# A change to a kernel

A Trainium2 kernel in raw Bass. Each change is traced through the code before it is run; then its result is given, and at the end why.

## The inputs

From the reference program:

~~~python
D_MODEL = 1024
BATCH = 1
SEQ = 128
DEPTH = 2
DEC_BATCH = 1
DEC_SEQ = 256
PAST_LEN = 128
GRID_W = 64
CHUNK = 128
Q_BLOCK = 128
EPS = 1e-6
H_SSD = 8
P_SSD = 64
D_SSD = H_SSD * P_SSD
G_SSD = 2
N_SSD = 64
CONV_W = 5
CONV_DIM = D_SSD + 2 * G_SSD * N_SSD
SSD_PROJ = D_SSD + CONV_DIM + 2 * H_SSD
H_RET = 4
DK_RET = 64
DV_RET = 64
D_RET = H_RET * DV_RET
RET_PROJ = 2 * H_RET * DK_RET + 2 * H_RET * DV_RET
H_MLA = 4
Q_RANK = 256
KV_RANK = 128
NOPE_DIM = 64
ROPE_DIM = 32
V_DIM = 64
D_MLA = H_MLA * V_DIM
MLA_PROJ = Q_RANK + KV_RANK + ROPE_DIM
ROPE_BASE = 10000.0
D_MIX = D_SSD + D_RET + D_MLA
D_IN = SSD_PROJ + RET_PROJ + MLA_PROJ
D_FF = -(-8 * D_MODEL // (3 * 256)) * 256
kernel_name = 'hybrid_ssd_retention_mla_diffusion_step'
~~~

The reference program's inputs, by name, type and shape:

~~~text
x_prompt: float32 [1, 128, 1024]
x_sample: float32 [1, 256, 1024]
c: float32 [1, 1024]
state_ssd: float32 [1, 2, 2, 8, 64, 64]
state_ret: float32 [1, 2, 2, 4, 64, 64]
cache_mla_ckv: float32 [1, 2, 128, 128]
cache_mla_krope: float32 [1, 2, 128, 32]
c_ctx: float32 [1024]
w_ada: float32 [2, 1024, 6144]
b_ada: float32 [2, 6144]
norm1_w: float32 [2, 1024]
w_in: float32 [2, 1024, 2736]
ssd_conv_w: float32 [2, 5, 768]
ssd_conv_b: float32 [2, 768]
ssd_dt_bias: float32 [2, 2, 8]
ssd_A_log: float32 [2, 2, 8]
ssd_D: float32 [2, 8]
ssd_norm_w: float32 [2, 512]
ret_decay_logit: float32 [2, 2, 4]
ret_gn_w: float32 [2, 256]
mla_q_norm_w: float32 [2, 256]
mla_w_uq: float32 [2, 256, 384]
mla_kv_norm_w: float32 [2, 128]
mla_w_ukv: float32 [2, 128, 512]
w_out: float32 [2, 1024, 1024]
norm2_w: float32 [2, 1024]
ffn_w1: float32 [2, 1024, 5632]
ffn_w2: float32 [2, 2816, 1024]
final_norm_w: float32 [1024]
~~~

## The kernel

This version passes the check below. Parts that the changes do not touch are left out, as marked.

~~~python
from contextlib import ExitStack
import numpy as np
import concourse.bass as bass
from concourse import mybir
F32 = mybir.dt.float32
F32R = mybir.dt.float32r
BF16 = mybir.dt.bfloat16
ALU = mybir.AluOpType
ACT = mybir.ActivationFunctionType
AX_X = mybir.AxisListType.X
P = 128
D = 1024
KD = D // P
DEPTH = 2
CTX, LAT = 128, 256
T = CTX + LAT
NCH = T // P
# ... lines 18 to 30 left out
BLK = KD * 2 * P
# ... lines 32 to 39 left out
TURNS = 5
CW = 32
# ... lines 42 to 53 left out
(K_ID, K_ONE, K_EPS, K_BADA, K_FN, K_COND, K_N1, K_SUM, EARLY) = columns(P, P, 1, DEPTH * 48, KD, 2 * KD, DEPTH * KD, 2)
# ... lines 55 to 63 left out
def program(nc, x_d, const_d, small_d, win_d, wdt_d, wout_d, wf1_d, wf2_d, wada0_d, wada_d, y_d, sssd_d, sret_d, ckv_d, kr_d):
    with ExitStack() as ctx:
# ... lines 66 to 75 left out
        ada0_in = [sem(f"ada0_in{m}") for m in range(KD)]
        const_in = sem("const_in")
# ... lines 78 to 95 left out
        ada_used = sem("ada_used")
        ada_out = sem("ada_out")
        ada_tr = sem("ada_tr")
        mod_ready = sem("mod_ready")
        zeroed = sem("zeroed")
        cond_ready = sem("cond_ready")
# ... lines 102 to 139 left out
        tr_ps = sem("tr_ps")
        tr_ready = sem("tr_ready")
        vte_ready = sem("vte_ready")
# ... lines 143 to 204 left out
        stage_in, ada_in = (stage_in0, stage_in1), (ada_in0, ada_in1, ada_in2, ada_in3)
# ... lines 206 to 210 left out
        stage = sb("stage", [P, 2, BLK])
# ... lines 212 to 216 left out
        cond = sb("cond", [P, KD, CW])
# ... lines 218 to 226 left out
        ps = ctx.enter_context(nc.psum_tensor("ps", [P, 8, 512], F32))
# ... lines 228 to 235 left out
        with ExitStack() as region:
            u = sb("u", [P, 16, T], F32, region)
            bt = sb("bt", [P, NCH, P], F32, region)
# ... lines 239 to 254 left out
            with ExitStack() as part:
                v = sb("v", [P, 6, CONVT], F32, part)
                xt = sb("xt", [P, NCH, 512], F32, part)
# ... lines 258 to 269 left out
            q_sq = (sout[:].rearrange("p d n -> p (d n)")[:, 0:T], bt[:].rearrange("p c n -> p (c n)"))
            lat_sq = ((upad[:, 4, 2:2 + CTX], 0, CTX), (rout[:], CTX, T))
            kvt, qr = xt, (ew[:, :, 0:2, :], stm)
            rp = ew[:, :, 2:4, :]
            vtr = [stm[:, b].rearrange("p g i -> p (g i)") for b in range(2)]
            ry, ry2 = (xt[:].rearrange("p c n -> p (c n)")[:, b * 2 * T:(b + 1) * 2 * T]
# ... lines 276 to 295 left out
        def cc(k, n=P):
            return const[:, k:k + n]
# ... lines 298 to 303 left out
        ident, ones = cc(K_ID), cc(K_ONE)
        tri = (cc(K_U), cc(K_L))
        after = (cc(K_SL), cc(K_SU))
        eps = cc(K_EPS, 1)
# ... lines 308 to 310 left out
        def bank(n):
            return 2 * ((n + 1) % 2)
        streams = ((0, 0, CTX), (1, CTX, T))
        block = ctx.enter_context(nc.Block())
        @block.sync
        def _(sp):
            def load_ada(p, k, w=1):
                for half in range(w):
                    b = k * w + half
                    sp.wait_ge(ada_used, p * KD + b + 1)
                    sp.dma_start(adas[:, b % 4, :], wada_d[(p - 2) * KD + b]).then_inc(ada_in[b % 4], 16)
            def load_w(L, n, src, width=BLK, i=0, per=0):
                j = slot(L, n)
                sp.wait_ge(w_split, i * per + (L * NB + n + 1))
                sp.dma_start(stage[:, j, 0:width], src).then_inc(stage_in[j], 16)
            def load_dt(L):
                if L:
                    sp.wait_ge(hid_lo_ready, L * KF)
                sp.dma_start(dt_stage, wdt_d[L]).then_inc(dt_in, 16)
            def load_win(L, n):
# ... lines 331 to 337 stand in the diff
                load_win(L, 1)
                if L == 0:
                    sp.wait_ge(ada0_in[4], 16)
                    sp.dma_start(small[:], small_d[0]).then_inc(small_in, 16)
                    sp.wait_ge(ada0_in[6], 16)
                    sp.dma_start(const[:, EARLY:CONSTW], const_d[:, EARLY:CONSTW]).then_inc(rest_in, 16)
                for k in ADA_BESIDE[0]:
                    load_ada(L * 6 + 2, k)
                for n in range(2, N_WIN):
                    load_win(L, n)
                    for k in ADA_BESIDE.get(n - 1, ()):
                        load_ada(L * 6 + 2, k)
                    if n == 7:
                        sp.wait_ge(ssd_state, L * 3 + 1)
                        sp.dma_start(sssd_d[L], sout[:].rearrange("p a b -> p (a b)")).then_inc(stored, 16)
                for i in range(2):
                    load_w(L, N_WIN + i, wout_d[L * N_WOUT + i])
                for k in range(KD):
                    load_ada(L * 6 + 3, k, 2)
                sp.wait_ge(ret_state, L * 4 + 2)
                sp.dma_start(sret_d[L], rout[:]).then_inc(stored, 16)
                sp.wait_ge(ck_ready, L * 3 + 3)
                sp.dma_start(ckv_d[L], ck[:, 0:CTX]).then_inc(stored, 16)
                sp.dma_start(kr_d[L], u[KR0:KR0 + ROPE, U_KR, 0:CTX]).then_inc(stored, 16)
# ... lines 362 to 368 left out
                if L + 1 < DEPTH:
                    sp.wait_ge(fact2, L * 2 + 2)
                    sp.dma_start(small[:], small_d[L + 1]).then_inc(small_in, 16)
                with sp.Fori(1, L * 2 + (N_F1 // 2 - 4)) as i:
                    load_up(i)
                for t in range(3 - 2 * L):
                    load_up(t + L * 2 + N_F1 // 2 - 4)
                    sp.wait_ge(rstd_ready, L * RSTD + 6)
# ... lines 377 to 379 left out
                with sp.Fori(0, N_F2 // 2) as i:
                    for j in range(2):
                        load_w(L, DOWN + j, wf2_d[L * N_F2 + i * 2 + j], F2BLK, i, 2)
            for k in range(0, KD, 2):
                sp.wait_ge(y_ready, k + 2)
                sp.dma_start(y_d[:, k:k + 2, :], sq[:, k:k + 2, :]).then_inc(stored, 16)
            sp.wait_ge(stored, 16 * (4 * DEPTH + KD // 2))
        @block.tensor
        def _(pe):
# ... lines 389 to 408 left out
            def ada_block(p, k, w=1):
                for half in range(w):
                    b = k * w + half
                    pe.wait_ge(ada_in[b % 4], p * 32 + 16 * (b // 4) - 48)
                    for j in range(4):
                        last = mm(ps[j * CW:(j + 1) * CW, 4, half * 256:half * 256 + 256], cond[:, k, :],
                                  adas[:, b % 4, j * 256:(j + 1) * 256], start=(b == 0), stop=(b == w * KD - 1))
                    last.then_inc(ada_used, 1)
            def ada_turn(turn, w=1, bank=4):
                pe.wait_ge(ada_out, turn + 1)
                for i in range(2 * w):
                    last = tp(ps[:, bank, i * P:(i + 1) * P], adac[:, i * P:(i + 1) * P], ident)
                last.then_inc(ada_tr, 1)
            def sum_squares(summed, total, squared, newest):
                pe.wait_ge(sq_summed, summed)
                mm(ps[:, 7, 0:T], ones, total, start=True, stop=False)
                pe.wait_ge(sq_ready, squared)
                mm(ps[:, 7, 0:T], ones, newest, start=False, stop=True).then_inc(ms_ready, 1)
            pe.sem_inc(w_used, 2)
            pe.sem_inc(ada_used, 4)
            pe.sem_inc(ada_tr, 1)
            def dt_tile(L, k, width):
                pe.wait_ge(h_ready, L * 16 + k + 1)
                last = split_mm(ps[0:16, 6, 0:width], (dthi[:, k * 16:k * 16 + 16], dtlo[:, k * 16:k * 16 + 16]),
                                hk(k, width), k, KD)
                if k == KD - 1:
                    last.then_inc(dt_used, 1)
            def win_tile(L, n, k, width):
                for s in range(2):
                    last = split_mm(ps[:, bank(n) + s, 0:width], wtile(slot(L, n), 2 * k + s), hk(k, width), k, KD)
                if k == KD - 1:
                    last.then_inc(w_used, 1)
            def win_block(L, n, beside=None):
                if n >= 2:
# ... lines 443 to 453 stand in the diff
                    pe.wait_ge(ada0_rows, m - 1)
                pe.wait_ge(ada0_in[m], 16)
                for k in range(KD):
                    j = k % 4
                    last = mm(ps[j * CW:(j + 1) * CW, 4, half], cond[:, k, :], ada0[m][:, k, :], start=(k < 4), stop=(k >= 4))
                    if k == 3:
                        last.then_inc(ada_used, 1)
                last.then_inc(ada_used, 1)
            def ada0_sum(m):
                pe.wait_ge(ada0_rows, m + 1)
                if m == 1:
                    pe.wait_ge(rstd_ready, 2)
                for p in range(2):
                    last = mm(ps[:, 5 + m % 2 * 2, 4 * m + 2 * p:4 * m + 2 * p + 2],
                              adac[:, m % 2 * 256 + p * P:m % 2 * 256 + p * P + P],
                              const[:, K_SUM:K_SUM + 2], start=True, stop=True)
                last.then_inc(ada0_tr, 1)
            def turn_dt(L):
                pe.wait_ge(dt_taken, L + 1)
                for c in range(NCH):
                    last = tp(ps[:, 5, c * 16:c * 16 + 16], nt[0:16, 0, c * P:c * P + P], const[0:16, K_ID:K_ID + 16])
                last.then_inc(dt_tr, 1)
            for m in range(2):
                ada0_chunk(m)
                ada0_sum(m)
            for m in range(KD):
                if m + 2 < KD:
                    ada0_chunk(m + 2)
                if m >= 4:
                    if m == 4:
                        w_ready(0, 1)
                    win_tile(0, 1, m - 4, T)
                if m + 2 < KD:
                    ada0_sum(m + 2)
                if m == 0:
                    pe.wait_ge(dt_split, 1)
                    w_ready(0, 0)
                dt_tile(0, m, T)
                win_tile(0, 0, m, T)
            win_tile(0, 1, 4, T)
            turn_dt(0)
            for k in range(5, KD):
                win_tile(0, 1, k, T)
            for L in range(DEPTH):
                if L:
                    pe.wait_ge(dt_split, L + 1)
                    w_ready(L, 0)
                    for k in range(KD):
                        dt_tile(L, k, TB)
                        win_tile(L, 0, k, TB)
                        if k == 4:
                            sum_squares(L * 12, ny[:, 1, :], L * 16, nv[:, 1, :])
                    pe.wait_ge(mod_ready, L * TURNS + 2)
                    win_block(L, 1)
                    turn_dt(L)
                for k in range(4):
                    ada_block(L * 6 + 2, k)
                win_block(L, 2)
                pe.wait_ge(rest_in, 16)
                pe.wait_ge(loga_ready, L * 2 + 2)
                for d in range(2):
                    mm(ps[:, 5, d * 24:d * 24 + 24], tri[d], loga[:, :, d, :], start=True, stop=True)
                    mm(ps[:, 5, 48 + d * 24:72 + d * 24], after[d], loga[:, :, d, :], start=True, stop=True)
                for c, d in STATE_JOBS[2:]:
                    last = mm(ps[d * 64:d * 64 + 64, 5, 96:96 + HS], ones[:, 0:64], loga[:, c, d, :],
# ... lines 519 to 522 left out
                        b, i0 = 6 + c // 2, (c % 2) * 256 + d * P
                        rows = loga_wide[:, (2 * c + d) * HS:(2 * c + d) * HS + 32]
                        for r in range(0, P, 32):
                            last = mm(ps[r:r + 32, b, i0:i0 + P], rows, tri[d], start=True, stop=True)
                last.then_inc(cumt_ps, 1)
                win_block(L, 3)
                pe.wait_ge(v_ready, L * 6 + 4)
                pe.wait_ge(cum_ready, L * 3 + 3)
                pe.wait_ge(cumt_rest, L + 1)
                def turn_values(c, bank):
                    for t in range(4):
                        last = tp(ps[:, bank, t * P:t * P + P], v[:, t, CS[c]:CS[c] + P], ident)
                    last.then_inc(tr_ps, 1)
                turn_values(0, 6)
                turn_values(1, 7)
                win_block(L, 4)
                pe.wait_ge(u_raw if L else u_ready, 4)
                turn_values(2, 0)
                for k in range(4, KD):
                    ada_block(L * 6 + 2, k)
                pe.wait_ge(v_ready, L * 6 + 6)
# ... lines 544 to 551 stand in the diff
                    for g in range(2):
# ... lines 553 to 558 stand in the diff
                    for m in range(2):
                        mm(ps[:, 2, 0:T], ones, q_sq[m], start=(m == 0), stop=(m == 1))
                    for part_sq, t0, t1 in lat_sq:
                        last = mm(ps[:, 3, t0:t1], ones, part_sq, start=True, stop=True)
                    last.then_inc(ms_ready, 1)
                pe.wait_ge(cumt_ready, L * 2 + 2)
                pe.wait_ge(sel_ready, 1)
                pe.wait_ge(mod_ready, L * TURNS + 3)
                for c in range(NCH):
                    for g in range(2):
                        q = 2 * c + g
                        rows = slice(g * 64, g * 64 + 64)
                        if q:
                            pe.wait_ge(stm_ready, L * 12 + 2 * q)
                        mm(ps[:, 7, 0:P], v[rows, 4, CS[c]:CS[c] + P], v[rows, 5, CS[c]:CS[c] + P],
                           start=True, stop=True).then_inc(score_ps, 1)
                        pe.wait_ge(seg_ready if q else ssd_state, L * 6 + q if q else L * 3 + 1)
                        if q >= 3:
                            pe.wait_ge(ec_ready, L * 8 + 2 * (q - 2))
                        for hh in range(HSG):
                            h = g * HSG + hh
# ... lines 580 to 603 left out
                        for pair in range(2):
                            heads = (2 * pair, 2 * pair + 1)
                            outs = [ps[o:o + 64, 4, (2 * g + pair) * P:(2 * g + pair) * P + P] for o in (0, 64)]
                            for hh, out in zip(heads, outs):
                                h = g * HSG + hh
                                last = mm(out, xt[:, c, h * 64:h * 64 + 64], ew[:, q % 2, hh, :], start=True, stop=(c == 0))
# ... lines 610 to 645 left out
                    last.then_inc(ry_ps, 1)
                hrow = slice(0, NOPE + ROPE)
                perm = const[hrow, K_PERM:K_PERM + NOPE + ROPE]
                def query(h):
                    if h >= 2:
                        pe.wait_ge(q_taken, L * HM + h - 1)
                    for k in range(2):
                        c0 = C_UQ + k * 384 + h * 96
                        last = mm(ps[0:96, h % 2, 0:T], small[:, c0:c0 + 96], u[:, U_MQ + k, :],
                                  start=(k == 0), stop=(k == 1))
                    last.then_inc(q_ps, 1)
                ret_states((0, 1))
                pe.wait_ge(qn_ready, L * 2 + 2)
                query(0)
                query(1)
                ret_states((2, 3))
                pe.wait_ge(ssd_y, L * 3 + 3)
                ada_block(L * 6 + 3, 0, 2)
                ada_block(L * 6 + 3, 1, 2)
                pe.wait_ge(u_ready, L * N_WIN + N_WIN)
                ret_scores(0)
# ... lines 667 to 678 stand in the diff
                    last = mm(ps[hrow, 5 + h // 2, (h % 2) * LAT:(h % 2) * LAT + LAT], perm, qh[hrow, h, CTX:T],
                              start=True, stop=True)
                    if h % 2:
# ... lines 682 to 697 stand in the diff
                last.then_inc(mu_ps, 1)
                wv = small[:, C_UKV + 256:C_UKV + 512]
                pe.wait_ge(rstd_ready, L * RSTD + 4)
                for kt in range(4):
                    if kt == 1:
                        pe.wait_ge(k_ready, L * HM + 2)
                    if kt >= 2:
# ... lines 705 to 711 stand in the diff
                pe.wait_ge(gsq_ready, L * 4 + 4)
                for m in range(2):
                    last = mm(ps[:, 5 + m, 0:T], cc(K_BD), ry2[:, m, :], start=True, stop=True)
                last.then_inc(ms_ready, 1)
                pe.wait_ge(kh_rope, L + 1)
                pe.wait_ge(k_ready, L * HM + HM)
                pe.wait_ge(vm_ready, L * 4 + 4)
                def wout_tile(half, m, b):
                    n = N_WIN + 2 * half + m // 4
                    if m % 4 == 0:
                        w_ready(L, n)
                    for k in range(KW2):
                        last = split_mm(ps[:, b, 0:T], wtile(slot(L, n), (m % 4) * KW2 + k), mix_t[half * KW2 + k], k, KW2)
                    last.then_inc(w_used if m % 4 == 3 else wo_ps, 1)
                def keys(c):
                    return (0, 1) if c == 0 else (CTX, 3)
                for i in range(NATT + 3):
                    if i == 1:
                        ada_turn(L * TURNS + 2, 2)
                    if i < NATT:
                        c, h = ATT[i]
# ... lines 733 to 758 left out
                    if 0 <= i - 2 < KD:
# ... lines 760 to 762 left out
                        if m == 1:
                            pe.wait_ge(mod_ready, L * TURNS + 4)
# ... lines 765 to 804 left out
                for t in range(3 - 2 * L):
                    p, turn = t + L * 6 + 5, t + L * TURNS + 3
                    for j in range(2):
                        for k in range(4 * j, 4 * j + 4):
                            if k == 0:
                                pe.wait_ge(ada_out, turn)
                            ada_block(p, k)
                        ffn_up(t + L * 2 + N_F1 // 2 - 4, j)
                    pe.wait_ge(mod_ready, turn + 1)
                    ada_turn(turn, bank=5)
# ... lines 815 to 834 left out
        def _(act):
            f = nc.scalar.activation
            def split_hi(L, n, width=BLK, i=0, per=0):
                g = L * NB + n
                act.wait_ge(w_used, i * per + (g + 1))
                act.wait_ge(stage_in[g % 2], i * (8 * per) + 16 * (g // 2 + 1))
                f(whi[:, g % 2, 0:width], stage[:, g % 2, 0:width], ACT.Copy).then_inc(w_hi, 1)
            def split_dt(L):
                act.wait_ge(dt_in, L * 16 + 16)
                act.wait_ge(dt_used, L)
                f(dthi[:], dt_stage, ACT.Copy).then_inc(dt_hi, 1)
# ... lines 846 to 854 left out
            def shifts_high(b):
                f(h_hi[:, :, T:TB], modl[:, b:b + KD, :], ACT.Copy).then_inc(shift_hi, 1)
            def scaled_high(k, a):
                for st, t0, t1 in streams:
                    last = f(h_hi[:, k, t0:t1], x[:, k, t0:t1], ACT.Copy, scale=modl[:, a + k, st:st + 1])
                last.then_inc(h_hi_ready, 1)
            def ffn_tile(L, i, j, width):
                split_hi(L, FFN + j + 2, width, i, 2)
                act.wait_ge(up_raw, L * N_F1 + i * 2 + (j + 3))
                gate = (ny, nt)[j][:, 0, :]
                for st, t0, t1 in streams:
                    last = f(gate[:, t0:t1], gate[:, t0:t1], ACT.Silu, bias=shifted[:, j, 0, st:st + 1])
                last.then_inc(silu_ready, 1)
                act.wait_ge(hid_ready, L * N_F1 + i * 2 + (j + 1))
                f(hid_hi[:, bass.ds(i * 2 + j, 1), :], (ny, nt)[j][:, 1:2, :], ACT.Copy).then_inc(hid_hi_ready, 1)
            def mix_high(L, k, src):
                if k < 6:
                    act.wait_ge(mix_src, L * 6 + k + 1)
                f(mix_t[k][0], src, ACT.Copy).then_inc(mix_hi, 1)
            def use_exp_and_ln():
# ... lines 875 to 889 stand in the diff
            split_dt(0)
            for m in range(KD):
                act.wait_ge(hn_ready, m + 1)
                f(h_hi[:, m, 0:T], sq[:, m, :], ACT.Copy).then_inc(h_hi_ready, 1)
                if m == 1:
                    split_hi(0, 1)
            for L in range(DEPTH):
                if L:
                    rstd(L * RSTD + 1, ps[:, 7:8, 0:T], 1, 1.0 / D)
                def silu_channels(t):
                    act.wait_ge(conv_ready, L * 6 + t + 1)
                    f(v[:, t, :], v[:, t, :], ACT.Silu, bias=sc(C_CB + t)).then_inc(v_ready, 1)
                def split_next(n):
                    if n < N_WIN - 1:
                        split_hi(L, n + 2)
                def copy_out(n):
                    act.wait_ge(w_used, n + 3)
                    b = bank(n)
                    if n < 3:
                        f(upad[:, 2 * n:2 * n + 2, 2:2 + CTX], ps[:, b:b + 2, 0:CTX], ACT.Copy)
                        last = f(upad[:, 2 * n:2 * n + 2, LATC + 2:LATC + 2 + LAT], ps[:, b:b + 2, CTX:T], ACT.Copy)
                    else:
                        last = f(u[:, 2 * n - 6:2 * n - 4, :], ps[:, b:b + 2, 0:T], ACT.Copy)
                    last.then_inc(u_ready, 1)
                def add_shift(n):
                    act.wait_ge(u_raw, n + 1)
                    for a in range(2):
                        for st, t0, t1 in streams:
# ... lines 918 to 924 left out
                def win_out(n):
                    (add_shift if L else copy_out)(n)
                def first_taps(t):
                    act.wait_ge(u_ready, L * N_WIN + t // 2 + 1)
                    for a in (t, t + 1):
                        f(v[:, a, :], upad[:, a, 0:CONVT], ACT.Copy, scale=sc(C_CW + a)).then_inc(tap_ready, 1)
                act.wait_ge(small_in, L * 16 + 16)
                if L == 0:
                    win_out(0)
                    split_next(0)
                else:
                    split_next(0)
                    win_out(0)
                    first_taps(0)
                    split_next(1)
                f(expa[:], sc(C_ALOG, 16), ACT.Exp).then_inc(exps_ready, 1)
                act.wait_ge(abs_ready, L + 1)
                f(sps[:], spp[:], ACT.Exp, scale=-1.0).then_inc(exps_ready, 1)
                if L == 0:
                    first_taps(0)
                    split_next(1)
                win_out(1)
                first_taps(2)
                act.wait_ge(cum_ps, L + 1)
                f(cum[:].rearrange("p d c h -> p (d c h)"), ps[:, 5, 0:48], ACT.Copy).then_inc(cum_ready, 1)
                f(tedt[:].rearrange("p d c h -> p (d c h)"), ps[:, 5, 48:96], ACT.Exp).then_inc(cum_ready, 1)
                f(cd[:], ps[:, 5, 96:96 + HS], ACT.Exp).then_inc(cum_ready, 1)
                act.wait_ge(cumt_ps, L + 1)
                f(cumt[:], cum_rows, ACT.Copy).then_inc(cumt_hi, 1)
                win_out(2)
                split_next(2)
                for t in range(4):
                    silu_channels(t)
                first_taps(4)
                win_out(3)
                split_next(3)
                for c in range(2):
                    act.wait_ge(tr_ps, L * 4 + c + 1)
                    f(xt[:, c, :], ps[:, 6 + c, :], ACT.Copy).then_inc(tr_ready, 1)
                for t in range(4, 6):
                    silu_channels(t)
                use_exp_and_ln()
                act.wait_ge(v_ready, L * 6 + 6)
                for g in range(2):
                    rows = slice(g * 64, g * 64 + 64)
                    for half in range(2):
                        f(cstack[half * 64:half * 64 + 64, g, :], v[rows, 5, CS[1]:CS[1] + LAT], ACT.Copy).then_inc(cc_ready, 1)
                act.wait_ge(tr_ps, L * 4 + 3)
                f(xt[:, 2, :], ps[:, 0, :], ACT.Copy).then_inc(tr_ready, 1)
                act.wait_ge(tr_ps, L * 4 + 4)
                f(bt[:].rearrange("p c n -> p (c n)"), ps[:, 5, P:P + T], ACT.Copy).then_inc(tr_ready, 1)
                for c in range(NCH):
                    for g in range(2):
                        q = 2 * c + g
                        if c:
                            act.wait_ge(row_ps, L * 6 + q + 1)
                            act.wait_ge(y_ps, L * 6 + q)
                            for d in range(2):
                                half = slice(d * 64, d * 64 + 64)
                                f(ec[half, g].rearrange("p h i -> p (h i)"), ps[half, 5 + d, :], ACT.Exp).then_inc(ec_ready, 1)
                        split_next(4 + q)
                        act.wait_ge(seg_ready, L * 6 + q + 1)
                        w = ew[:, q % 2].rearrange("p h i -> p (h i)")
                        f(w, w, ACT.Exp).then_inc(e_ready, 1)
                        win_out(4 + q)
                        if q == 3:
                            act.wait_ge(u_ready, L * N_WIN + 8)
                            act.wait_ge(stored, L * 64 + 16)
                            for m in range(2):
                                f(q_sq[m], u[:, U_MQ + m, :], ACT.Square)
                            for part_sq, t0, t1 in lat_sq:
                                f(part_sq, u[:, U_CKV, t0:t1], ACT.Square).then_inc(gsq_ready, 1)
                        if q == 4:
                            act.wait_ge(ms_ready, L * RSTD + 2)
# ... lines 999 to 1003 left out
                        if q == 5:
                            for cr in range(NCH - 1):
                                act.wait_ge(kv_ps, L * 3 + cr + 1)
                                f(kvt[:, cr, :], ps[:, 5 + cr, :], ACT.Copy).then_inc(kv_ready, 1)
                            win_out(10)
                            act.wait_ge(y_ps, L * 6 + 6)
                            act.wait_ge(kv_ps, L * 3 + NCH)
                            f(kvt[:, NCH - 1, :], ps[:, 5 + NCH - 1, :], ACT.Copy).then_inc(kv_ready, 1)
                        if q == 0:
                            act.wait_ge(rest_in, 16)
                            for d in range(2):
                                for r in range(HR):
                                    f(rmt[d][:, r % 2, r // 2, :], cc((K_PF, K_PB)[d]), ACT.Exp,
                                      scale=lg[:, d * HR + r:d * HR + r + 1])
                                for m in range(2):
                                    f(rq[d][:, m, :], cc((K_IP, K_IB)[d]), ACT.Exp,
                                      scale=lg[:, 8 + 2 * m + d:9 + 2 * m + d])
                                f(ter[:, d, :], lg[:, d * HR:d * HR + HR], ACT.Exp, scale=cc(K_PC + d, 1))
# ... lines 1022 to 1025 left out
                f(u[:, U_Z:U_Z + 4, :], u[:, U_Z:U_Z + 4, :], ACT.Silu).then_inc(gates_ready, 1)
                def take_query(h):
                    act.wait_ge(q_ps, L * HM + h + 1)
                    f(qh[0:96, h, :], ps[0:96, h % 2, 0:T], ACT.Copy).then_inc(q_taken, 1)
# ... lines 1030 to 1032 left out
                f(u[:, U_G:U_G + 2, :], u[:, U_G:U_G + 2, :], ACT.Silu).then_inc(gates_ready, 1)
                use_exp_and_ln()
                rrow = slice(KR0, KR0 + ROPE)
                f(ck[:, P:2 * P], sc(C_CKV, P), ACT.Copy).then_inc(ck_ready, 1)
                f(kr[rrow, 0:CTX], u[rrow, U_KR, 0:CTX], ACT.Copy).then_inc(kr_ready, 1)
                f(kr[rrow, CTX:2 * P], small[rrow, C_KR:C_KR + P], ACT.Copy).then_inc(kr_ready, 1)
# ... lines 1039 to 1047 left out
                for h in range(HM):
                    act.wait_ge(k_ps, L * 2 + h // 2 + 1)
                    f(kh[0:64, h, :], ps[h % 2 * 64:h % 2 * 64 + 64, 2 + h // 2, 0:512], ACT.Copy).then_inc(k_ready, 1)
                for kt in range(4):
                    act.wait_ge(vm_ps, L * 4 + kt + 1)
                    f(vm[:, kt, :], ps[:, 2 if kt % 2 else 7, 0:256], ACT.Copy).then_inc(vm_ready, 1)
# ... lines 1054 to 1059 left out
                for i in range(NATT + 2):
# ... lines 1061 to 1067 left out
                    if i >= 2:
# ... lines 1069 to 1073 left out
                        f(pt[:, a % 2, 0:nk * P], ps[:, 2 + a % 2, 0:nk * P], ACT.Copy).then_inc(pt_ready, 1)
# ... lines 1075 to 1095 left out
                nc.scalar.preload_act_table(ACT.Silu)
# ... lines 1097 to 1108 left out
                use_exp_and_ln()
# ... lines 1110 to 1124 left out
        def _(dve):
# ... lines 1126 to 1131 left out
            def split_lo(L, n, width=BLK, i=0, per=0):
                g = L * NB + n
                dve.wait_ge(w_hi, i * per + (g + 1))
                tt(wlo[:, g % 2, 0:width], stage[:, g % 2, 0:width], whi[:, g % 2, 0:width].bitcast(F32), ALU.subtract)\
# ... lines 1136 to 1139 left out
            def ada_rows(p, w=1):
                dve.wait_ge(ada_used, p * KD + w * KD + 4)
                nc.vector.tensor_copy(adac[:, 0:w * 256], ps[:, 4, 0:w * 256]).then_inc(ada_out, 1)
            def ada_mod(turn, p, w=1, bank=4):
                dve.wait_ge(ada_tr, turn + 1)
                for half in range(w):
                    for st in range(2):
                        t0 = (p + half) * PART_TILES
                        last = nc.vector.tensor_tensor(
                            mod[:, bass.ds(t0, PART_TILES), st].rearrange("p (j i) -> p j i", j=4),
                            ps[:, bank, half * 256:half * 256 + 256].rearrange("p (i j w) -> p j i w", i=2, j=4)[:, :, :, st],
                            const[:, bass.ds(t0 + K_BADA, PART_TILES)].rearrange("p (j i) -> p j i", j=4), ALU.add)
                last.then_inc(mod_ready, 1)
# ... lines 1153 to 1175 left out
            def residual(L, bank, m, gate):
                for s, (t0, t1) in enumerate(((0, CTX), (CTX, T))):
                    xm = x[:, m:m + 1, t0:t1] if isinstance(m, int) else x[:, bass.ds(m, 1), t0:t1]
                    gm = modl[:, gate + m, s:s + 1] if isinstance(m, int) else modl[:, bass.ds(m + gate, 1), s]
                    last = stt(xm, ps[:, bank:bank + 1, t0:t1], gm, xm, ALU.mult, ALU.add)
                last.then_inc(x_ready, 1)
            def wout_residual(L, half, m, bank):
# ... lines 1183 to 1186 left out
                residual(L, bank, m, 16)
            def mixer_gates(L):
                dve.wait_ge(mod_ready, L * TURNS + 3)
# ... lines 1190 to 1193 left out
            nc.vector.memset(cond[:], 0.0).then_inc(zeroed, 1)
            nc.vector.memset(upad[:], 0.0).then_inc(zeroed, 1)
            dve.wait_ge(const_in, 16)
# ... lines 1197 to 1213 left out
            def normed(m):
                tt(sq[:, m, :], x[:, m, :], nv[:, 0, :], ALU.mult)
            def modulated(m):
                dve.wait_ge(ada0_tr, m + 1)
                step(tt(modl[:, bass.ds(m, 2, step=8), :],
                        ps[:, 5 + m % 2 * 2, 4 * m:4 * m + 4].rearrange("p (a s) -> p a s", a=2),
                        const[:, bass.ds(K_BADA + m, 2, step=8)].unsqueeze(2).to_broadcast([P, 2, 2]), ALU.add))
                step(stt(modl[:, 8 + m, :], modl[:, 8 + m, :], 1.0, cc(K_N1 + m, 1).to_broadcast([P, 2]), ALU.add, ALU.mult))
                for st, t0, t1 in streams:
                    last = ts(sq[:, m, t0:t1], sq[:, m, t0:t1], modl[:, 8 + m, st:st + 1], modl[:, m, st:st + 1],
                              ALU.mult, ALU.add)
                last.then_inc(hn_ready, 1)
            def normed_low(m):
                dve.wait_ge(h_hi_ready, m + 1)
                tt(h_lo[:, m, 0:T], sq[:, m, :], h_hi[:, m, 0:T].bitcast(F32), ALU.subtract).then_inc(h_ready, 1)
            split_lo(0, 0)
            ada0_taken(0)
            rstd(1, ps[:, 7:8, 0:T], 1, 1.0 / D)
            normed(0)
            for m in range(KD):
                modulated(m)
                if m == 0:
                    ada0_taken(1)
                    split_dt(0)
                if m == 3:
                    split_lo(0, 1)
                if m < KD - 1:
                    normed(m + 1)
                normed_low(m)
                if m + 2 < KD:
                    ada0_taken(m + 2)
            dve.wait_ge(rest_in, 16)
            nc.vector.tensor_copy(sel[:], cc(K_SEL, HS)).then_inc(sel_ready, 1)
            for L in range(DEPTH):
                if L:
                    split_lo(L, 1)
                    rstd(L * RSTD + 1, ps[:, 7:8, 0:T], 1, 1.0 / D)
                def evac(n):
                    dve.wait_ge(w_used, L * NB + n + 3)
                    if n >= 2:
                        dve.wait_ge(u_ready, L * N_WIN + n - 1)
                    b = bank(n)
                    shifted_from(n % 2, b)
                    if n < 3:
                        tt(upad[:, 2 * n:2 * n + 2, 2:2 + CTX], ps[:, b:b + 2, 0:CTX], over(nv[:, 0, 0:CTX], 2), ALU.mult)
                        last = tt(upad[:, 2 * n:2 * n + 2, LATC + 2:LATC + 2 + LAT], ps[:, b:b + 2, CTX:T],
                                  over(nv[:, 0, CTX:T], 2), ALU.mult)
                    else:
                        last = tt(u[:, 2 * n - 6:2 * n - 4, :], ps[:, b:b + 2, 0:T], over(nv[:, 0, :], 2), ALU.mult)
# ... lines 1263 to 1315 left out
                    dt_biased()
                    split_lo(L, 3)
                    step_sizes()
                conv_pair(2)
                if L:
                    evac(2)
                dve.wait_ge(cumt_hi, L + 1)
                rest = ny[:].rearrange("p a t -> p (a t)")
                tt(rest, cum_rows, cumt[:], ALU.subtract).then_inc(cumt_rest, 1)
                dve.wait_ge(cumt_rest, L + 1)
                low = slice(CUMR[1], P)
                nc.vector.tensor_copy(cumt[low, :], rest[low]).then_inc(cumt_ready, 1)
                dve.wait_ge(cumt_ready, L * 2 + 1)
                low = slice(CUMR[2], P)
                tt(cumt[low, :], rest[low], cumt[low, :], ALU.subtract).then_inc(cumt_ready, 1)
                split_lo(L, 4)
                conv_pair(4)
                if L:
                    evac(3)
                dve.wait_ge(cum_ready, L * 3 + 3)
                for d in range(2):
                    tt(tedt[:, d], tedt[:, d], dts[:, 0:48].rearrange("p (c d h) -> p d c h", c=NCH, d=2)[:, d],
                       ALU.mult).then_inc(tedt_ready, 1)
                split_lo(L, 5)
                h8 = "p (h n) -> p h n"
                dve.wait_ge(h0_copied, L + 1)
                for d, half in enumerate(halves):
# ... lines 1343 to 1351 stand in the diff
                    tt(enter[1 - d][half], enter[1 - d][half], ps[half, 4, :], ALU.add).then_inc(ssd_state, 1)
                def skip(c):
                    dve.wait_ge(y_ps, L * 6 + 2 * c + 2)
                    for m in range(4):
                        vin = v[:, m, CS[c]:CS[c] + P]
                        last = stt(vin, vin, sc(C_DSK + m), ps[:, 4, m * P:m * P + P], ALU.mult, ALU.add)
                    last.then_inc(ssd_y, 1)
                for c in range(NCH):
                    for g in range(2):
                        q = 2 * c + g
                        dve.wait_ge(score_ps, L * 6 + q + 1)
                        if q >= 2:
                            dve.wait_ge(amat_ready, L * 6 + q - 1)
                        for d in range(2):
                            tt(stm[:, d, g, :], ps[:, 7, 0:P], tri[d], ALU.mult).then_inc(stm_ready, 1)
                        if L:
                            evac(4 + q)
                        dve.wait_ge(row_ps, L * 6 + q + 1)
                        if q >= 2:
                            dve.wait_ge(y_ps, L * 6 + q - 1)
                        if c:
# ... lines 1373 to 1488 left out
                ada_rows(L * 6 + 3, 2)
                for i in range(NATT + 1):
# ... lines 1491 to 1510 left out
                    if i == 1:
                        ada_mod(L * TURNS + 2, L * 6 + 3, 2)
# ... lines 1513 to 1531 left out
                dve.wait_ge(mod_ready, L * TURNS + 4)
# ... lines 1533 to 1563 left out
                for t in range(3 - 2 * L):
                    i, p, turn = t + L * 2 + N_F1 // 2 - 4, t + L * 6 + 5, t + L * TURNS + 3
                    ffn_tile(i, 0, BLK)
                    ada_rows(p)
                    ffn_tile(i, 1, BLK)
                    ada_mod(turn, p, bank=5)
                dve.wait_ge(mod_ready, L * TURNS + 5)
                nc.vector.tensor_copy(modl[:, 40:48, :], mod[:, base(L, 40), :]).then_inc(gate2_ready, 1)
                dve.wait_ge(gate2_ready, L + 1)
                if L + 1 < DEPTH:
                    dve.wait_ge(mod_ready, (L + 1) * TURNS + 2)
                    nc.vector.tensor_copy(modl[:, 0:8, :], mod[:, base(L + 1, 0), :]).then_inc(fact1, 1)
                    stt(modl[:, 8:16, :], mod[:, base(L + 1, 8), :], 1.0, spread(cc(K_N1 + (L + 1) * KD, KD), 2, [P, KD]),
# ... lines 1577 to 1594 left out
            for k in range(KD):
                stt(sq[:, k, :], x[:, k, :], cc(K_FN + k, 1), nv[:, 0, :], ALU.mult, ALU.mult).then_inc(y_ready, 1)
        @block.gpsimd
        def _(pool):
            g = nc.gpsimd
            dtv = dts[:, 0:48].rearrange("p (c d h) -> p c d h", c=NCH, d=2)
            for L in range(DEPTH):
# ... lines 1602 to 1605 left out
                for s, (c, d) in enumerate(STATE_JOBS):
                    pool.wait_ge(tr_ready, L * 4 + c + 1)
                    g.tensor_tensor(vte[s].rearrange(h8, h=HS), xt[:, c, :].rearrange(h8, h=HS),
# ... lines 1609 to 1657 left out
def constants(b_ada, final_w, conds, n1):
# ... lines 1659 to 1688 left out
    a[:, K_COND:K_COND + 2 * KD] = conds
# ... lines 1690 to 1696 left out
def kernel(x_prompt, x_sample, c, state_ssd, state_ret, cache_mla_ckv, cache_mla_krope, c_ctx, w_ada, b_ada, norm1_w,
# ... lines 1698 to 1718 left out
    xt = cat([arr(x_prompt)[0], arr(x_sample)[0]]).T.reshape(KD, P, T).transpose(1, 0, 2)
# ... lines 1720 to 1744 left out
        arr(mla_w_ukv).reshape(n, P, HM, 2, 64).transpose(0, 1, 3, 2, 4).reshape(n, P, 512)], axis=2)
# ... lines 1746 to 1751 left out
    for name, a in dict(x=xt, const=const, small=small, win=win, wdt=wdt, wout=wout, wf1=wf1, wf2=wf2,
# ... lines 1753 to 1767 left out
~~~

## The check

Each version is built for the chip and then run in the instruction-level simulator with its race detector on. The run must end, and the outputs must be finite and agree with the reference within bounds. A version can fail by a data race, a semaphore race, a deadlock, NaN or inf, wrong values, a read of memory that it has not written, or a refusal by the build. The simulator fills memory that was never written with NaN and refuses most reads of bytes that still belong to an earlier tile.

## Change 1, to the kernel above

~~~diff
--- before.py
+++ after.py
@@ -331,7 +331,8 @@
                 load_w(L, n, win_d[L * N_WIN + n])
             sp.dma_start(const[:, 0:EARLY], const_d[:, 0:EARLY]).then_inc(const_in, 16)
             for L in range(DEPTH):
-                load_win(L, 0)
+                if L:
+                    load_win(L, 0)
                 load_dt(L)
                 if L == 0:
                     sp.wait_ge(ada0_in[1], 16)
@@ -443,11 +444,11 @@
                     pe.wait_ge(u_raw if L else u_ready, n - 1)
                 wide_block(L, n, bank(n), width=TB if L else T, beside=beside)
             pe.wait_ge(const_in, 16)
-            pe.wait_ge(cond_ready, 1)
             for k in range(KD // 2):
                 pe.wait_ge(sq0_pairs, k + 1)
                 last = mm(ps[:, 7, 0:T], ones, sq[:, k, :], start=(k == 0), stop=(k == KD // 2 - 1))
             last.then_inc(ms_ready, 1)
+            pe.wait_ge(cond_ready, 1)
             def ada0_chunk(m):
                 half = slice(m % 2 * 256, m % 2 * 256 + 256)
                 if m >= 2:
@@ -544,8 +545,6 @@
                 for c in range(NCH):
                     last = tp(ps[:, 5, P + c * P:P + c * P + P], v[:, 4, CS[c]:CS[c] + P], ident)
                 last.then_inc(tr_ps, 1)
-                pe.wait_ge(tr_ready, L * 4 + 3)
-                ada_turn(L * TURNS + 1, bank=7)
                 pe.wait_ge(tr_ready, L * 4 + 4)
                 for s, (c, d) in enumerate(STATE_JOBS):
                     pe.wait_ge(vte_ready, L * 4 + s + 1)
@@ -553,6 +552,7 @@
                         last = mm(ps[d * 64:d * 64 + 64, 6 - s // 2 * 2, g * 256:g * 256 + 256],
                                   bt[:, c, g * 64:g * 64 + 64], vte[s][:, g * 256:g * 256 + 256], start=True, stop=True)
                     last.then_inc(st_ps, 1)
+                ada_turn(L * TURNS + 1, bank=7)
                 def query_sums():
                     pe.wait_ge(gsq_ready, L * 4 + 2)
                     pe.wait_ge(u_raw if L else u_ready, 9)
@@ -667,12 +667,13 @@
                 mm(ps[hrow, 7, 0:LAT], perm, u[hrow, U_KR, CTX:T], start=True, stop=True).then_inc(krot_ps, 1)
                 query(2)
                 query(3)
+                ada_block(L * 6 + 3, 2, 2)
                 pe.wait_ge(gsq_ready, L * 4 + 3)
                 pe.wait_ge(kr_ready, L * 3 + 3)
                 for m in range(4):
                     last = mm(ps[:, 7, 0:T], ones, sq_c[:, m, :], start=(m == 0), stop=(m == 3))
                 last.then_inc(ms_ready, 1)
-                ada_block(L * 6 + 3, 2, 2)
+                ada_block(L * 6 + 3, 3, 2)
                 pe.wait_ge(ret_state, L * 4 + 4)
                 pe.wait_ge(q_taken, L * HM + HM)
                 for h in range(HM):
@@ -682,16 +683,16 @@
                         last.then_inc(rot_ps, 1)
                 ret_values(0)
                 ret_scores(1)
-                ada_block(L * 6 + 3, 3, 2)
+                ada_block(L * 6 + 3, 4, 2)
                 ret_values(1)
                 ret_scores(2)
-                ada_block(L * 6 + 3, 4, 2)
+                ada_block(L * 6 + 3, 5, 2)
                 ret_values(2)
                 pe.wait_ge(ck_ready, L * 3 + 3)
                 for hp in range(2):
                     c0 = C_UKV + hp * 128
                     mm(ps[:, 2 + hp, 0:512], small[:, c0:c0 + 128], ck[:, 0:512], start=True, stop=True).then_inc(k_ps, 1)
-                ada_block(L * 6 + 3, 5, 2)
+                ada_block(L * 6 + 3, 6, 2)
                 pe.wait_ge(ry_taken, L + 1)
                 for m in range(2):
                     last = mm(ps[:, m, 0:T], cc(K_BD), ry[:, m, :], start=True, stop=True)
@@ -705,7 +706,6 @@
                         pe.wait_ge(vm_ready, L * 4 + kt - 1)
                     mm(ps[:, 2 if kt % 2 else 7, 0:256], ck[:, kt * P:kt * P + P], wv, start=True, stop=True)\
                         .then_inc(vm_ps, 1)
-                ada_block(L * 6 + 3, 6, 2)
                 ada_block(L * 6 + 3, 7, 2)
                 pe.wait_ge(q_ready, L * 2 + 2)
                 pe.wait_ge(centred, L + 1)
@@ -875,15 +875,15 @@
                 nc.scalar.preload_act_table_set("natural_log_exp_and_others")
             act.dma_start(x[:, 0:KD // 2, :], x_d[:, 0:KD // 2, :]).then_inc(x_in0, 16)
             act.dma_start(x[:, KD // 2:KD, :], x_d[:, KD // 2:KD, :]).then_inc(x_in1, 16)
+            act.dma_start(stage[:, 0, :], win_d[0]).then_inc(stage_in[0], 16)
             for m in range(KD):
                 act.dma_start(ada0[m], wada0_d[m].rearrange("p (k n) -> p k n", k=KD)).then_inc(ada0_in[m], 16)
-            use_exp_and_ln()
+            act.wait_ge(const_in, 16)
+            act.wait_ge(zeroed, 1)
+            f(cond[:, :, 0:2], cc(K_COND, 2 * KD).rearrange("p (k s) -> p k s", s=2), ACT.Silu).then_inc(cond_ready, 1)
             act.wait_ge(x_in1, 16)
             for k in range(KD // 2, KD):
                 f(sq[:, k, :], x[:, k, :], ACT.Square).then_inc(sq0_ready, 1)
-            act.wait_ge(const_in, 16)
-            act.wait_ge(zeroed, 2)
-            f(cond[:, :, 0:2], cc(K_COND, 2 * KD).rearrange("p (k s) -> p k s", s=2), ACT.Silu).then_inc(cond_ready, 1)
             use_exp_and_ln()
             split_hi(0, 0)
             rstd(1, ps[:, 7:8, 0:T], 1, 1.0 / D)
@@ -1343,9 +1343,9 @@
                     tt(enter[1 - d][half].rearrange(h8, h=HS), small[half, C_H0S:C_H0S + 512].rearrange(h8, h=HS),
                        cd[half].unsqueeze(2).to_broadcast([64, HS, 64]), ALU.mult).then_inc(hs_decayed, 1)
                 ada_rows(L * 6 + 2)
-                ada_mod(L * TURNS + 1, L * 6 + 2, bank=7)
                 dve.wait_ge(st_ps, L * 4 + 2)
                 nc.vector.tensor_copy(sout[:].rearrange("p d n -> p (d n)"), ps[:, 6, :]).then_inc(ssd_state, 1)
+                ada_mod(L * TURNS + 1, L * 6 + 2, bank=7)
                 dve.wait_ge(st_ps, L * 4 + 4)
                 dve.wait_ge(hs_decayed, L * 2 + 2)
                 for d, half in enumerate(halves):
~~~

### Trace

1. The hunks:
 - sp: `load_win(0, 0)` is dropped. ACT gains a DMA of `win_d[0]` into `stage[:, 0, :]`, `stage_in[0]` +16.
 - PE: `cond_ready` wait moves below the first sum of squares (bank 7).
 - PE: `tr_ready >= L*4+3` is deleted; `ada_turn(L*TURNS+1, bank=7)` moves behind the four state jobs (banks 6, 4).
 - PE: `ada_block(L*6+3, k, 2)` for k = 2..6 is issued earlier (bank 4, `adas`, `ada_used`).
 - ACT: the first table preload goes; the Silu into `cond` precedes the Squares; `zeroed` threshold 2 becomes 1.
 - DVE: `ada_mod(L*TURNS+1, ...)` moves behind the `sout` copy.

2. Is the first stage load still counted correctly? `split_hi(0, 0)` waits `stage_in[0] >= 16`, met by the ACT DMA. The next slot-0 load is n = 2, behind `w_split >= 3` against n = 0's 1. The split of block 0 follows the 16, so two increments on `stage_in[0]` are not in flight together. A wait was removed, not an increment. At the head of the kernel `stage` has no earlier printed user. Closed.

3. Does the moved `cond_ready` wait leave a reader early? The intervening matmuls read `ones` and `sq`, behind `const_in` and `sq0_pairs`. The first reader of `cond` is `ada0_chunk(0)`, now directly behind the wait. Closed.

4. Does `zeroed >= 1` suffice for `cond`? DVE's first memset is `cond[:]`, the second `upad[:]`; one FIFO engine makes the first increment the cond one. For `upad`, ACT's first write, `copy_out(0)`, comes after `act.wait_ge(hn_ready, m + 1)`, whose DVE increments lie after the memset in that FIFO. `const_in` comes from sp's unconditional DMA, so no cycle. Square is cheap filler in a Silu set and `use_exp_and_ln()` still precedes the rstd. Closed.

5. Bank 7 for the moved turn: `turn_values(1, 7)` is copied by ACT before its second `tr_ready` increment; PE waits `tr_ready >= L*4+4` before the jobs and hence before the turn. The deleted threshold 3 is implied by 4. The later score matmul into bank 7 waits `mod_ready >= L*TURNS+3`. Closed.

6. Which banks do the state jobs write? `ps[d * 64:d * 64 + 64, 6 - s // 2 * 2, ...]`: s = 0, 1 give bank 6; s = 2, 3 give bank 4. Both columns halves g = 0, 1 are written, 0..511, with `start=True`.

7. What stands in bank 4 then? `for k in range(4, KD): ada_block(L * 6 + 2, k)` finishes its sums in `ps[..., 4, 0:256]` just earlier on PE. DVE evacuates them in `ada_rows(L * 6 + 2)`: wait `ada_used >= p*8+12`, copy `ps[:, 4, 0:256]` to `adac`, `ada_out` +1. Does anything make PE job s = 2 wait for that copy?

8. Before the change, `ada_turn` with turn = L*5+1 ran ahead of the jobs and held `pe.wait_ge(ada_out, turn + 1)`; for L = 0 that is `ada_out >= 2`. It was the order between the DVE read and the overwrite. Now it comes after all four jobs.

9. Remaining waits ahead of job s = 2: `tr_ready >= L*4+4` comes from ACT copies of banks 0 and 5; `vte_ready >= L*4+3` comes from Pool, whose printed wait is `tr_ready >= L*4+c+1`. The Pool product presumably needs `tedt`, but DVE publishes `tedt_ready` before `split_lo(L, 5)`, the `h0_copied` wait, the decay products and only then `ada_rows`. Nothing printed on this path carries a later DVE point. Pool's four lines before the loop are left out; no printed line there supplies `ada_out`.

10. Trip with L = 0: PE ends `ada_block(2, 7)`, transposes `v`, and runs s = 0, 1, 2. DVE may still be in `split_lo(0, 5)`, a wide subtract. Then s = 2 writes bank 4 before or during the copy. The Trainium skill says two engines on one bank and quadrant need a semaphore, a TensorE write against a VectorE read included. Column overlap 0..255 also destroys the modulation rows. The finding stands.

11. Does the DVE move deadlock? `ada_rows` needs `ada_used`, `st_ps >= L*4+2` needs only jobs 0 and 1, and `ada_mod` needs the turn after jobs; no cycle.

12. The shifted `ada_block`s keep k = 0..7 in order, each behind its `ada_in` count, and all start after `ssd_y >= L*3+3`, so bank 4's y values have been read. sp's loads need only earlier `ada_used` counts. Closed.

13. Forecast: the PE write of bank 4 by state jobs 2 and 3 is unordered with the DVE read in `ada_rows`. The race detector should report it; stale or overwritten modulation values would be its consequence. The remaining doubt is the omitted Pool lines.

Verdict before the run: it fails with a data race (chance of passing: 6 in 100).

### Result

The version failed with a data race.

~~~text
PsumBankConflict: PSUM bank conflict (core 0): PE WRITE(ps) and the earlier DVE READ(ps) both use PSUM bank 4, partitions 0-31, and nothing orders them: the earlier instruction is DVE instruction #131 and engine PE is only synchronized with DVE instructions through #127.
Prior Instruction I-6475 : DVE TensorCopy wait:S[ada_used]>=28 out=[dt.float32@adac_set:[[512, 128], [1, 256]]] in=[dt.float32@ps_set+2048:[[4096, 128], [1, 256]]]  update:S[ada_out]++1
Current Instruction I-955 :  PE Matmult wait:S[vte_ready]>=3 out=[dt.float32@ps_set+2048:[[4096, 64], [1, 256]]] in=[dt.float32@amat_set:[[1024, 128], [1, 256]], dt.float32@bt_set+128:[[384, 128], [1, 64]]] start_tensor_calc=True stop_tensor_calc=True tile_size=(128, 64) tile_position=(0, 0) 
~~~

## Trying a fix

Steps 7 to 10 found it: DVE #131 is the `ada_rows` copy of bank 4 (`ada_used` >= 28), the PE Matmult is job s = 2 (`vte_ready` >= 3), synchronized only through #127. Job 2 needs the `ada_out` count of `ada_turn`; jobs 0 and 1 do not.

~~~diff
--- before.py
+++ after.py
@@ -548,4 +548,6 @@
                 pe.wait_ge(tr_ready, L * 4 + 4)
                 for s, (c, d) in enumerate(STATE_JOBS):
+                    if s == 2:
+                        pe.wait_ge(ada_out, L * TURNS + 2)
                     pe.wait_ge(vte_ready, L * 4 + s + 1)
                     for g in range(2):
~~~

The count `L * TURNS + 2` is what `ada_turn(L * TURNS + 1)` already waits for, so jobs 2 and 3 now follow the copy of bank 4. No cycle arises: `ada_rows` comes before DVE's `st_ps` waits, and its `ada_used` count is complete before the jobs. The moved turn and `ada_mod` keep their places. The remaining risk is a second fault, perhaps in the later shifted `ada_block` calls, beside left-out lines. Chance of passing: 88 in 100.

The patched version passed the check.

The run bears out the forecast: with the `ada_out` wait at `s == 2` the check passes, though the patched version was not run on a chip. The patch cures the fault and undoes no line of the change. Jobs 0 and 1 still run ahead of that wait; jobs 2 and 3 give up only running ahead of the copy or beside it, which was never safe. No hunk was tested alone, so none is proven by itself.

## Why change 1 failed

The deciding rule is the one on the Trainium skill's PSUM page: a TensorE write and a VectorE read of one bank and quadrant need a semaphore between them. Before the change, the `ada_out` wait inside `ada_turn` gave that order to the jobs behind it. On a chip, overlapping accesses would bring a collision error and wrong reads; an earlier overwrite would corrupt the modulation rows.

The trace in hindsight. Steps 7 to 9 decided it: the moved turn had carried the only printed wait for that copy's `ada_out` count ahead of the jobs that overwrite bank 4. Step 4's "Square is cheap filler in a Silu set" is an assumption. Step 9 rested on left-out Pool lines and a presumed `tedt` dependence; the message settles that no path, Pool's included, brings PE as far as the copy. The trace named no second fault, and the patched version showed none.

To carry over. When a block that waits on a semaphore moves behind other work of its engine, check whether that wait also protected memory which the overtaking instructions use, here PSUM bank 4 rather than the block's own bank 7.
